# A change to a kernel

A Trainium2 kernel in Tile. Each change is traced through the code before it is run; then its result is given, and at the end why.

## The inputs

From the reference program:

~~~python
D_MODEL = 1024
BATCH = 1
SEQ = 256
DEPTH = 2
MLSTM_HEADS = 4
MLSTM_QK_DIM = 64
MLSTM_V_DIM = 128
MLSTM_CONV = 4
MLSTM_CHUNK = 64
DSA_HEADS = 8
DSA_HEAD_DIM = 64
DSA_LATENT = 128
IDX_HEADS = 8
IDX_DIM = 32
IDX_TOPK_MAX = 256
QUERY_BLOCK = 128
REL_BUCKETS = 32
REL_MAX_DIST = 128
D_FF = 2816
N_EXPERTS = 8
TOP_K = 2
D_FF_EXPERT = 3584
MOE_BLOCK = 256
N_DENSE = (DEPTH + 1) // 2
N_MOE = DEPTH // 2
DN_ALPHA = (2 * DEPTH) ** 0.25
DN_BETA = (8 * DEPTH) ** -0.25
LN_EPS = 1e-5
A_QK = 2 * MLSTM_HEADS * MLSTM_QK_DIM
A_V = MLSTM_HEADS * MLSTM_V_DIM
A_GATE = 2 * MLSTM_HEADS
B_Q = DSA_HEADS * DSA_HEAD_DIM
I_Q = IDX_HEADS * IDX_DIM
PROJ_SIZES = (A_QK, A_V, A_V, A_GATE, B_Q, DSA_LATENT, I_Q, IDX_DIM, IDX_HEADS, D_MODEL, D_MODEL)
D_IN_PROJ = sum(PROJ_SIZES)
kernel_name = 'hybrid_mlstm_dsa_moe_deepnorm'
_drawn_inputs = setup_inputs
def setup_inputs(seed: int = 0) -> dict:
    key = jax.random.key(seed)
    ks = jax.random.split(key, 24)
    nrm = lambda k, shape, sc: jax.random.normal(k, shape, jnp.float32) * sc
    D = D_MODEL
    gate_bias = jnp.stack([nrm(ks[3], (DEPTH, MLSTM_HEADS), 0.1),
                           3.0 + nrm(ks[4], (DEPTH, MLSTM_HEADS), 0.5)], axis=1)
    return {
        'x': nrm(ks[0], (BATCH, SEQ, D), 1.0),
        'w_in': nrm(ks[1], (DEPTH, D, D_IN_PROJ), D ** -0.5),
        'mlstm_conv_w': nrm(ks[2], (DEPTH, MLSTM_CONV, A_QK), MLSTM_CONV ** -0.5),
        'mlstm_gate_bias': gate_bias,
        'mlstm_norm_g': 1.0 + nrm(ks[5], (DEPTH, A_V), 0.02),
        'dsa_kv_norm_g': 1.0 + nrm(ks[6], (DEPTH, DSA_LATENT), 0.02),
        'dsa_w_uk': nrm(ks[7], (DEPTH, DSA_HEADS, DSA_HEAD_DIM, DSA_LATENT), DSA_HEAD_DIM ** -0.5),
        'dsa_w_uv': nrm(ks[8], (DEPTH, DSA_HEADS, DSA_LATENT, DSA_HEAD_DIM), DSA_LATENT ** -0.5),
        'rel_bias': nrm(ks[9], (REL_BUCKETS, DSA_HEADS), 0.5),
        'w_branch_a': nrm(ks[10], (DEPTH, A_V, D), A_V ** -0.5 * DN_BETA),
        'w_branch_b': nrm(ks[11], (DEPTH, B_Q, D), B_Q ** -0.5 * DN_BETA),
        'w_out': nrm(ks[12], (DEPTH, D, D), D ** -0.5 * DN_BETA),
        'ln_g': 1.0 + nrm(ks[13], (DEPTH, 2, D), 0.02),
        'ln_b': nrm(ks[14], (DEPTH, 2, D), 0.02),
        'dense_w_gate': nrm(ks[15], (N_DENSE, D, D_FF), D ** -0.5),
        'dense_w_up': nrm(ks[16], (N_DENSE, D, D_FF), D ** -0.5),
        'dense_w_down': nrm(ks[17], (N_DENSE, D_FF, D), D_FF ** -0.5 * DN_BETA),
        'router_w': nrm(ks[18], (N_MOE, D, N_EXPERTS), D ** -0.5),
        'expert_w_gate': nrm(ks[19], (N_MOE, N_EXPERTS, D, D_FF_EXPERT), D ** -0.5),
        'expert_w_up': nrm(ks[20], (N_MOE, N_EXPERTS, D, D_FF_EXPERT), D ** -0.5),
        'expert_w_down': nrm(ks[21], (N_MOE, N_EXPERTS, D_FF_EXPERT, D), D_FF_EXPERT ** -0.5 * DN_BETA),
    }
def setup_inputs(seed=0):
    import zlib
    import numpy as np
    out = dict(_drawn_inputs(seed))
    spreads = {}
    factors = {'mlstm_norm_g': 8.0, 'dsa_kv_norm_g': 8.0, 'rel_bias': 2.688}
    for name, (base, spread) in spreads.items():
        noise = np.random.default_rng([zlib.crc32(name.encode()), seed]).standard_normal(out[name].shape)
        drawn = base * np.exp(spread * noise) if base else spread * noise
        out[name] = __import__('jax').numpy.asarray(drawn.astype(out[name].dtype))
    for name, factor in factors.items():
        out[name] = (out[name] * factor).astype(out[name].dtype)
    return out
~~~

## The kernel

This version passes the check below. Parts that the changes do not touch are left out, as marked.

~~~python
import math
from contextlib import ExitStack
from functools import partial
import numpy as np
import concourse.bacc as bacc
import concourse.bass as bass
import concourse.tile as _tile
from concourse import mybir
from concourse.bass_utils import run_bass_kernel_spmd as _run
from concourse.masks import make_identity
from concourse._compat import with_exitstack
F32 = mybir.dt.float32
F32R = mybir.dt.float32r
I32 = mybir.dt.int32
U32 = mybir.dt.uint32
AF = mybir.ActivationFunctionType
OP = mybir.AluOpType
AX = mybir.AxisListType
PSUM = bass.MemoryType.PSUM
DRAM = bass.MemoryType.DRAM
D = 1024
S = 256
DEPTH = 2
KT = D // 128
TT = S // 128
NH_A = 4
DV = 128
NH_B = 8
NI = 8
TOPK = min(256, S // 4)
BUCKETS = 32
MAX_DIST = 128
FF = 2816
FFE = 3584
NE = 8
CH = 512
CAPS = (96, 64, 96, 64, 96, 64, 96, 64)
CHUNKS = (1024, 1024, 1024, 512)
NMOE = 14
ALPHA = (2 * DEPTH) ** 0.25
EPS = 1e-5
NEG = -1e30
GONE = -3.0e38
O_QK, O_V, O_O, O_IF, O_BQ, O_BC, O_IQ, O_IK, O_IW, O_GA, O_GB, O_END = (
    0, 512, 1024, 1536, 1544, 2056, 2184, 2440, 2472, 2480, 3504, 4528)
U_SP, U_IQ, U_BQ, U_QK, U_V, U_O, U_GA, U_GB, U_BA, U_BB, U_OUT, U_N = (
    0, 1, 2, 4, 6, 8, 10, 14, 18, 20, 22, 26)
@with_exitstack
def tile_hybrid_decoder(
    ctx: ExitStack,
    tc: _tile.TileContext,
    x: bass.AP,
    xt: bass.AP,
    wmix: bass.AP,
    wkv: bass.AP,
    small: bass.AP,
    normg: bass.AP,
    relb: bass.AP,
    bucket1h: bass.AP,
    lng: bass.AP,
    lnb: bass.AP,
    wdense: bass.AP,
    router: bass.AP,
    experts: bass.AP,
    out: bass.AP,
):
    nc = tc.nc
    order = {"pe": None, "on": False}
    def in_order(f):
        def g(*args, **kw):
            i = f(*args, **kw)
            if order["on"]:
                if order["pe"]:
                    after(i, order["pe"])
                order["pe"] = i
            return i
        return g
    mm = in_order(nc.tensor.matmul)
    transpose = in_order(nc.tensor.transpose)
    cpool = ctx.enter_context(tc.tile_pool(name="cpool", bufs=1))
    wpool = ctx.enter_context(tc.tile_pool(name="wpool", bufs=1))
    xpool = ctx.enter_context(tc.tile_pool(name="xpool", bufs=1))
    psA = ctx.enter_context(tc.tile_pool(name="psA", bufs=4, space=PSUM))
    psB = ctx.enter_context(tc.tile_pool(name="psB", bufs=4, space=PSUM))
    dpool = ctx.enter_context(tc.tile_pool(name="dpool", bufs=1, space=DRAM))
    def phase(name):
        return tc.tile_pool(name=name, bufs=1, reuse_waits="tile")
    before_moe = ExitStack()
    spool = before_moe.enter_context(phase("shared"))
    hpool = before_moe.enter_context(phase("split"))
    def bankA(name, dt=F32):
        return psA.tile([128, 512], dt, tag="A", name=name)
    def bankB(name, dt=F32):
        return psB.tile([128, 512], dt, tag="B", name=name)
    NRAW, NHL, NEND = 4, 4, 2
    ring = {"pool": {"raw": None, "hl": None}, "raw": 0, "hl": 0, "iraw": 0, "ihl": 0, "end": None}
    def extend(pool, raw, hl, hlpool=None, end=None):
        ring.update(pool={"raw": pool, "hl": hlpool or pool}, raw=raw, hl=hl, iraw=0, ihl=0, end=end)
    def pick(kind, shared):
        end = ring["end"] if kind == "raw" else None
        n = ring[kind] + shared + (NEND if end else 0)
        i = ring["i" + kind] % n
        ring["i" + kind] += 1
        if end and i >= n - NEND:
            return end, NEND
        return (ring["pool"][kind], ring[kind]) if i < ring[kind] else (wpool if kind == "raw" else hpool, shared)
    def load(src, name, parts=1, turns=None):
        pool, bufs = pick("raw", NRAW)
        raw = pool.tile([128, 2048], F32, tag="raw", name=f"{name}_r", bufs=bufs)
        w = 2048 // parts
        for p in turns or range(parts):
            d = nc.sync.dma_start(raw[:, p * w:(p + 1) * w], src[:, p * w:(p + 1) * w])
            if ring.get("seq"):
                after(d, ring["seq"])
            if "seq" in ring:
                ring["seq"] = d
        return raw
    class Unit:
        def __init__(self, raw, name, parts=2, eng=None, tiles=None):
            self.raw, self.w, self.eng = raw, 2048 // parts, eng or nc.vector
            self.halves = []
            self.h, self.l = tiles or ([], [])
            for i in range(0 if tiles else 2):
                pool, bufs = pick("hl", NHL)
                self.h.append(pool.tile([128, 1024], F32R, tag="hi", name=f"{name}_h{i}", bufs=bufs))
                self.l.append(pool.tile([128, 1024], F32R, tag="lo", name=f"{name}_l{i}", bufs=bufs))
            if parts == 2:
                self.split(0)
                self.split(1)
        def split(self, p):
            o = p * self.w
            r = self.raw[:, o:o + self.w]
            h = nc.scalar.copy(self.hi(o, self.w), r)
            self.halves.append((h, self.eng.tensor_sub(self.lo(o, self.w), r, self.hi(o, self.w).bitcast(F32))))
        def part(self, tiles, o, n):
            w = 2048 // len(tiles)
            return tiles[o // w][:, o % w:o % w + n]
        def hi(self, o, n):
            return self.part(self.h, o, n)
        def lo(self, o, n):
            return self.part(self.l, o, n)
    def after(later, earlier):
        tc.add_manual_dep(later.ins, earlier.ins.name,
                          mybir.DependencyInfo(mybir.DependencyClass.NoSync, mybir.DependencyReason.DATA),
                          reason="order on one engine")
    def mm3(ps, lh, ll, rh, rl, start, stop):
        mm(ps, lh, rh, start=start, stop=False)
        mm(ps, lh, rl, start=False, stop=False)
        mm(ps, ll, rh, start=False, stop=stop)
    xraw = wpool.tile([128, 2048], F32, tag="raw", name="xt_r", bufs=NRAW)
    first = wpool.tile([128, 2048], F32, tag="raw", name="sp0_r", bufs=NRAW)
    for p in range(4):
        o = slice(p * 512, (p + 1) * 512)
        nc.sync.dma_start(xraw[:, o], xt[:, o])
        nc.sync.dma_start(first[:, o], wmix[0, U_SP][:, o])
    ring["iraw"] = 2
    xres = [xpool.tile([128, D], F32, name=f"xres{tt}") for tt in range(TT)]
    ident = cpool.tile([128, 128], F32, name="ident")
    make_identity(nc, ident)
    identr = cpool.tile([128, 128], F32R, name="identr")
    nc.vector.tensor_copy(identr, ident)
    ones = spool.tile([128, 128], F32, name="ones")
    nc.vector.memset(ones, 1.0)
    onesc = spool.tile([128, 1], F32, name="onesc")
    nc.vector.memset(onesc, 1.0 / 128.0)
    tri = spool.tile([128, 128], F32, name="tri")
    nc.gpsimd.affine_select(tri, ones, pattern=[[1, 128]], compare_op=OP.is_gt, fill=0.0,
                            base=0, channel_multiplier=-1)
    trir = cpool.tile([128, 128], F32R, name="trir")
    nc.vector.tensor_copy(trir, tri)
    onesr = cpool.tile([128, 128], F32R, name="onesr")
    nc.vector.tensor_copy(onesr, ones)
    cmask = spool.tile([128, S], F32, name="cmask")
# ... lines 174 to 176 left out
    nhalf = cpool.tile([128, 4], F32, name="nhalf")
    nc.vector.memset(nhalf, -0.5)
    sel = spool.tile([4, 4, 128], F32, name="sel")
    for h in range(4):
        nc.vector.tensor_copy(sel[:, h, :], ident[0:4, h:h + 1].to_broadcast([4, 128]))
    ones4 = spool.tile([4, S], F32, name="ones4")
    nc.vector.memset(ones4, 1.0)
    iota = cpool.tile([128, 352], F32, name="iota")
    def count_up(dst, pattern, base=0):
        nc.gpsimd.iota(dst, pattern=pattern, base=base, channel_multiplier=0, allow_small_or_imprecise_dtypes=True)
# ... lines 187 to 189 left out
    turnof = cpool.tile([128, NE], F32, name="turnof")
    count_up(turnof.rearrange("p (a b) -> p a b", a=NE // 2), [[1, NE // 2], [NE // 2, 2]], base=-1)
    capof = cpool.tile([128, NE], F32, name="capof")
    count_up(capof.rearrange("p (a b) -> p a b", a=NE // 2), [[0, NE // 2], [-32, 2]], base=96)
    rwb = spool.tile([128, KT, NE + 2], F32, name="rwb")
    rw = rwb[:, :, 0:NE]
    rgb = cpool.tile([128, KT, 2 * NE], F32, name="rgb")
    gbsum = cpool.tile([128, 2 * NE], F32, name="gbsum")
    rlg = cpool.tile([128, TT, NE], F32, name="rlg")
    rm8 = cpool.tile([128, TT, NE], F32, name="rm8")
    rix = cpool.tile([128, TT, NE], U32, name="rix")
    bias_d = dpool.tile([NH_B, 512], F32, name="bias_d")
    t1 = spool.tile([128, NH_B, S], F32, name="t1")
    relt = cpool.tile([BUCKETS, NH_B], F32, name="relt")
# ... lines 204 to 229 left out
    def new_xT():
        return (xpool.tile([128, KT, S], F32R, tag="xTh", name="xTh"),
                xpool.tile([128, KT, S], F32R, tag="xTl", name="xTl"))
    xT = new_xT()
    ufirst = Unit(first, "sp0", 4)
    for p in range(4):
# ... lines 236 to 238 left out
        nc.vector.tensor_sub(xT[1][:, ks], xi, xT[0][:, ks].bitcast(F32))
        ufirst.split(p)
    def rsqrt(pool, var, n, tag):
        b = 2 if n < 64 else 1
        pool = xpool if tag == "ln" else pool
        ve = pool.tile([128, n], F32, tag=f"{tag}e", name=f"{tag}e", bufs=b)
        nc.vector.tensor_scalar(ve, var, EPS, None, op0=OP.add)
        rs = pool.tile([128, n], F32, tag=f"{tag}r", name=f"{tag}r", bufs=b)
        ring["pow"] = nc.gpsimd.tensor_tensor(rs, ve, nhalf[:, :n], op=OP.pow)
        return rs
    def load_ln(l, i, alloc):
        gb = []
        for n, src in (("g", lng), ("b", lnb)):
            t_ = alloc(f"ln{n}{l}{i}")
            nc.gpsimd.dma_start(t_, src[l, i].partition_broadcast(128))
            gb.append(t_)
        return gb
    def add_stats(tt, srcs, st=None):
        st = st or xpool.tile([128, 2, 6], F32, tag="lnst", name="lnst", bufs=2)
        for c, ps in srcs:
            xc = xres[tt][:, c * 512:(c + 1) * 512]
            if ps is not None:
                nc.vector.scalar_tensor_tensor(xc, xc, ALPHA, ps, op0=OP.mult, op1=OP.add)
            nc.vector.bn_stats(st[:, c], xc)
        return st
    def halves(tt):
        return [xres[tt][:, c * 512:(c + 1) * 512] for c in range(2)]
    def moments(st):
        mv = xpool.tile([128, 2], F32, tag="lnmv", name="lnmv", bufs=2)
        nc.vector.bn_aggr(mv, st)
        return mv, rsqrt(None, mv[:, 1:2], 1, "ln")
    def ln_center(tt, mv, gb):
        for c, xc in enumerate(halves(tt)):
            nc.vector.scalar_tensor_tensor(xc, xc, mv[:, 0:1], gb[0][:, c * 512:(c + 1) * 512],
                                           op0=OP.subtract, op1=OP.mult)
    def ln_scale(tt, rs, gb, cs=range(2)):
        for c in cs:
            xc = halves(tt)[c]
            i = nc.vector.scalar_tensor_tensor(xc, xc, rs, gb[1][:, c * 512:(c + 1) * 512], op0=OP.mult, op1=OP.add)
        return i
    def layer_norm(tt, st, gb):
        mv, rs = moments(st)
        ln_center(tt, mv, gb)
        ln_scale(tt, rs, gb)
    def transpose_split(src, dst, tt, name, scale=1.0, gs=None):
        for g in gs or range(src.shape[1] // 512):
# ... lines 285 to 297 left out
    def mixer(l, pool, poolk, xT, vus, ahead):
        xh, xl = xT
        def k4(name, dt=F32):
            return poolk.tile([128, 1024], dt, tag="k4", name=name, bufs=12)
        def proj_steps(ps, u, col):
            for k in range(KT):
                o = k * 256 + col
                mm3(ps, u.hi(o, 128), u.lo(o, 128), xh[:, k], xl[:, k], k == 0, k == KT - 1)
                yield
        def projT(ps, u, col):
            for _ in proj_steps(ps, u, col):
                pass
        def xlhs(i, k, tt):
            return xT[i][:, k, tt * 128:(tt + 1) * 128]
        def proj(pss, us, lhs=xlhs, t_outer=False, tts=range(TT)):
            order = [(a, tt) for tt in tts for a in range(2)] if t_outer else \
                [(a, tt) for a in range(2) for tt in range(TT)]
            for a, tt in order:
                for k in range(4):
                    kk = 4 * a + k
                    wh, wl = us[a].hi(k * 512, 512), us[a].lo(k * 512, 512)
                    mm(pss[tt], lhs(0, kk, tt), wh, start=(kk == 0), stop=False)
                    mm(pss[tt], lhs(0, kk, tt), wl, start=False, stop=False)
                    mm(pss[tt], lhs(1, kk, tt), wh, start=False, stop=(kk == KT - 1))
        def wu(i, name, parts=1):
            return Unit(load(wmix[l, i], f"{name}{l}", parts), f"{name}{l}")
        def values():
            pss = [bankA("pv0"), bankA("pv1")]
            us = [u() for u in vus]
            for tt in range(TT):
                if l and tt:
                    to_T(xT, tt)
                proj(pss, us, t_outer=True, tts=(tt,))
            for tt in range(TT):
                nc.scalar.copy(vt[:, tt, :, 0:DV], pss[tt].rearrange("p (h d) -> p h d", h=4))
        vt = pool.tile([128, TT, 4, DV + 1], F32, name="vt")
# ... lines 334 to 336 left out
        sml = pool.tile([128, 19], F32, name="sml")
# ... lines 338 to 340 left out
        kv = pool.tile([128, 1024], F32, name="kv")
        ukt, uvt = kv[:, 0:512], kv[:, 512:1024]
        ng = pool.tile([128, 512], F32, name="ng")
# ... lines 344 to 346 left out
        ik = pool.tile([128, S], F32, tag="s1", name="ik", bufs=10)
# ... lines 348 to 352 left out
        iwT = pool.tile([NI, S], F32, tag="s1", name="iwT", bufs=10)
        nc.vector.tensor_scalar(iwT, psp[0:NI, 0:S], 1.0 / 16.0, None, op0=OP.mult)
        irow = pool.tile([4, S], F32, tag="s1", name="irow", bufs=10)
        nc.vector.tensor_scalar(irow, psp[32:36, 0:S], gbs[:, 0:1], None, op0=OP.add)
        frow = pool.tile([4, S], F32, tag="s1", name="frow", bufs=10)
# ... lines 358 to 360 left out
        bcs = pool.tile([128, S], F32, tag="s1", name="bcs", bufs=10)
# ... lines 362 to 366 left out
        sq = pool.tile([128, S], F32, tag="s1", name="sq", bufs=10)
        nc.vector.tensor_mul(sq, bcs, bcs)
        iq = pool.tile([128, 2, S], F32, name="iq")
# ... lines 370 to 375 left out
        dg = pool.tile([128, S], F32, tag="s1", name="dg", bufs=10)
# ... lines 377 to 381 left out
        ckv = pool.tile([128, S], F32, tag="s1", name="ckv", bufs=10)
# ... lines 383 to 389 left out
        iw = pool.tile([128, TT, NI], F32, name="iw")
        nc.vector.tensor_copy(iw.rearrange("p t i -> p (t i)"), pt[:, 0:TT * NI])
        bq = k4("bq").rearrange("p (j t) -> p j t", j=4)
        def queries():
            for g in range(2):
                u = wu(U_BQ + g, f"bq{g}")
                ps = bankA(f"pbq{g}")
                for j in range(2):
                    projT(ps[:, j * S:(j + 1) * S], u, j * 128)
                    if j:
                        nc.scalar.copy(bq[:, 2 * g:2 * g + 2].rearrange("p j t -> p (j t)"), ps)
                    yield
# ... lines 402 to 404 left out
        for tt in range(TT):
            n = 128 * (tt + 1)
            cm = cmask[:, S - n:]
            acc = pool.tile([128, n], F32, tag=f"acc{tt}", name=f"acc{tt}", bufs=1)
# ... lines 409 to 416 left out
            for r in range(4):
                rl = pool.tile([128, 2, S], F32, tag="relu", name=f"relu{tt}{r}", bufs=2)
# ... lines 419 to 423 left out
            m8 = pool.tile([128, 8], F32, tag="m8", name="m8", bufs=2)
# ... lines 425 to 428 left out
            smr = pool.tile([128, n], F32R, tag=f"smr{tt}", name=f"smr{tt}", bufs=1)
# ... lines 430 to 455 left out
        for tt in range(TT):
            t_ = pool.tile([128, 512], F32, tag="ag", name=f"ag{tt}", bufs=2)
# ... lines 458 to 461 left out
        def query_keys():
            for g in range(2):
# ... lines 464 to 467 left out
                for j in range(2):
                    jj = 2 * g + j
                    ub = pool.tile([128, S + 3], F32, tag="ub", name=f"ub{jj}", bufs=2)
                    nc.vector.memset(ub[:, 0:3], 0.0)
                    nc.scalar.copy(ub[:, 3:], ps[:, j * S:(j + 1) * S])
                    cv = pool.tile([128, S], F32, tag="cv", name=f"cv{jj}", bufs=2)
# ... lines 474 to 477 left out
                    th = pool.tile([128, S], F32, tag="th", name=f"th{jj}", bufs=2)
# ... lines 479 to 482 left out
        def fill(n):
            for _ in range(n):
                next(qks, None)
        def logits(tt):
            n = 128 * (tt + 1)
            nm = pool.tile([128, NH_B], F32, tag="nm", name=f"nm{tt}", bufs=2)
            sums = pool.tile([128, NH_B], F32, tag="sums", name=f"sums{tt}", bufs=2)
# ... lines 490 to 514 left out
        def weigh(tt, lgs, sums):
# ... lines 516 to 530 left out
            rsum = pool.tile([128, NH_B], F32, tag="rsum", name=f"rsum{tt}", bufs=2)
            nc.vector.reciprocal(rsum, sums)
            return pTs, rsum
        def values_b(tt, pTs, rsum):
# ... lines 535 to 541 left out
            yb = pool.tile([128, 512], F32, tag="yab", name=f"yb{tt}", bufs=2)
# ... lines 543 to 559 left out
        ab = pool.tile([4, S], F32, tag="s1", name="ab", bufs=10)
# ... lines 561 to 563 left out
        lf = pool.tile([4, S], F32, tag="s1", name="lf", bufs=10)
        nc.vector.scalar_tensor_tensor(lf, frow, 0.0, ab, op0=OP.min, op1=OP.subtract)
        Bc = pool.tile([4, S], F32, tag="s1", name="Bc", bufs=10)
        nc.vector.tensor_tensor_scan(Bc, ones4, lf, 0.0, OP.mult, OP.add)
        arow = pool.tile([4, S], F32, tag="s1", name="arow", bufs=10)
        nc.vector.tensor_sub(arow, irow, Bc)
        Mr = pool.tile([4, S], F32, tag="s1", name="Mr", bufs=10)
        nc.vector.tensor_tensor_scan(Mr, ones4, arow, 0.0, OP.mult, OP.max)
        em = pool.tile([4, S], F32, tag="s1", name="em", bufs=10)
# ... lines 573 to 579 left out
        cols = pool.tile([128, TT, 2, 4], F32, name="cols")
        nc.vector.tensor_copy(cols.rearrange("p a b c -> p (a b c)"), pcol[:, 0:16])
        DT0 = k4("DT0").rearrange("p (h t) -> p h t", h=4)
        DT1 = pool.tile([128, 4, 128], F32, name="DT1")
# ... lines 584 to 603 left out
        for h in range(4):
# ... lines 605 to 610 left out
            P = pool.tile([128, S + 128], F32, tag="PTm", name=f"PTm{h}", bufs=4)
# ... lines 612 to 616 left out
        def gates(w, c):
            base = (U_GA if w == "a" else U_GB) + 2 * c
            us = [wu(base, f"g{w}{c}0"), wu(base + 1, f"g{w}{c}1")]
            pss = [bankA(f"pg{w}{c}{tt}") for tt in range(TT)]
            proj(pss, us)
            t_ = k4(f"tg{w}{c}").rearrange("p (t d) -> p t d", t=TT)
            for tt in range(TT):
                nc.scalar.activation(t_[:, tt], pss[tt], AF.Tanh, scale=0.5)
            tg[w, c] = t_
        gates("a", 0)
        for tt in range(TT):
            ya = pool.tile([128, 512], F32, tag="yab", name=f"ya{tt}", bufs=2)
            den = pool.tile([128, 4], F32, tag="den", name=f"den{tt}", bufs=2)
            mv = pool.tile([128, 4, 2], F32, tag="mv", name=f"mv{tt}", bufs=2)
            pn = []
            for g in range(2):
# ... lines 633 to 641 left out
                st = pool.tile([128, 2, 6], F32, tag="gst", name="gst", bufs=2)
# ... lines 643 to 647 left out
            r = pool.tile([128, 4], F32, tag="gr", name="gr", bufs=2)
            nc.vector.reciprocal(r, den)
            vv = pool.tile([128, 4], F32, tag="gv", name="gv", bufs=2)
# ... lines 651 to 653 left out
            rr2 = pool.tile([128, 4], F32, tag="grr", name="grr", bufs=2)
# ... lines 655 to 678 left out
        def merged(c):
            for tt in range(TT):
                transpose_split(mg[tt], mT[tt], None, f"tm{tt}", scale=0.5, gs=(c,))
# ... lines 682 to 701 left out
        if l:
            gbt = xpool.tile([128, KT, S], F32R, tag="xTl", name="lngb").rearrange("p k t -> p (k t)").bitcast(F32)
            gb = load_ln(l, 0, lambda n: gbt[:, (n[2] == "b") * D:(n[2] == "b") * D + D])
        else:
            gb = load_ln(l, 0, k4)
        held = [[bankA(f"pwo{c}{tt}") for tt in range(TT)] for c in range(2)]
        us, sts, xf, pr, mom, copied = [], [], [], [], [], []
        def turn_x(tt, g):
            ps = bankB(f"txr{tt}{g}")
            for j in range(4):
                k = 4 * g + j
                transpose(ps[:, j * 128:(j + 1) * 128], xres[tt][:, k * 128:(k + 1) * 128], ident)
            copied.append(nc.scalar.copy(xf[tt][:, 512 * g:512 * g + 512], ps))
        def route(tt, gs):
# ... lines 716 to 721 left out
            if 1 in gs:
                mv, rs = mom[tt]
                nc.vector.scalar_tensor_tensor(rlg[:, tt], gbsum[:, 0:NE], mv[:, 0:1], pr[tt][:, 0:NE],
                                               op0=OP.mult, op1=OP.add)
# ... lines 726 to 728 left out
        def added(tt, c):
            if c == 0:
                sts.append(xpool.tile([128, 2, 6], F32, tag="lnst", name="lnst", bufs=2))
            add_stats(tt, [(c, held[c][tt])], sts[tt])
        def centered(tt):
            mv, rs = moments(sts[tt])
            mom.append((mv, rs))
            ln_center(tt, mv, gb)
        def meanwhile(q, tt):
            if (q, tt) == (1, 0):
                added(0, 0)
            elif (q, tt) == (3, 0):
                x2 = xpool.tile([128, KT, S], F32R, tag="xTh", name="xf").rearrange("p k t -> p (k t)").bitcast(F32)
                xf.extend(x2[:, t_ * D:(t_ + 1) * D] for t_ in range(TT))
                added(0, 1)
            elif (q, tt) == (1, 1):
# ... lines 745 to 758 left out
        for q, tt in ((0, 0), (0, 1), (1, 0), (2, 0), (3, 0), (1, 1), (2, 1), (3, 1)):
# ... lines 760 to 766 left out
            for k in range(4):
                kk = 4 * a + k
                wh, wl = us[q].hi(k * 512, 512), us[q].lo(k * 512, 512)
                mm(held[c][tt], mT[tt][0][:, kk], wh, start=(kk == 0), stop=False)
                mm(held[c][tt], mT[tt][0][:, kk], wl, start=False, stop=False)
                mm(held[c][tt], mT[tt][1][:, kk], wh, start=False, stop=(kk == KT - 1))
            if l:
                meanwhile(q, tt)
            elif (q, tt) == (3, 0):
                layer_norm(0, add_stats(0, [(c, held[c][0]) for c in range(2)]), gb)
            elif (q, tt) == (2, 1):
                ahead[0].eng = nc.gpsimd
# ... lines 779 to 783 left out
        if l:
            return mom, gb
        layer_norm(1, add_stats(1, [(c, held[c][1]) for c in range(2)]), gb)
        return nxt
    def to_T(xT, tt):
        transpose_split(xres[tt], xT, tt, f"tx{tt}")
    class Lazy:
        def __init__(self, src, name):
            self.src, self.name, self.val, self.eng, self.parts = src, name, None, None, 1
            self.tiles, self.cuts, self.turns = None, None, None
        def __call__(self):
            if self.val is None:
                raw = load(self.src, self.name, self.parts, self.turns)
                cuts = self.cuts or max(2, self.parts)
                self.val = Unit(raw, self.name, cuts, self.eng, self.tiles and self.tiles(self.name))
                if cuts > 2:
                    for p in self.turns or range(cuts):
                        self.val.split(p)
            return self.val
    def ffn_stream(pool, items, between=None):
# ... lines 804 to 817 left out
        def hidden(it, tt):
            width = it["width"]
            h = pool.tile([128, 512], F32, tag="hh", name=f"h{it['name']}{tt}", bufs=len(it["lhs"]))[:, 0:width]
            it["h", tt] = h
            return (nc.scalar.activation(h, it["p", 0, tt], AF.Silu), nc.vector.tensor_mul(h, h, it["p", 1, tt]))
        def turn(it, tt):
            width, h = it["width"], it["h", tt]
            pT = bankA(f"pT{it['name']}{tt}")
            for k in range(width // 128):
                transpose(pT[:, k * 128:(k + 1) * 128], h[:, k * 128:(k + 1) * 128], ident)
            tags, n = (("xeh", "xel"), 3) if it.get("final") else (("hTh", "hTl"), len(it["lhs"]))
            hh, hl = (pool.tile([128, 1024 if it.get("final") else 512], F32R, tag=t, name=f"{t}{it['name']}{tt}",
                                bufs=n)[:, 0:512] for t in tags)
            it["hT", tt] = (hh, hl)
            return (nc.scalar.copy(hh[:, 0:width], pT[:, 0:width]),
                    nc.vector.tensor_sub(hl[:, 0:width], pT[:, 0:width], hh[:, 0:width].bitcast(F32)))
# ... lines 834 to 849 left out
        for it in items:
            ntt, na = len(it["lhs"]), len(it["us"][0])
            late = it["last"] and ntt == 2
            def gate(tt):
                for a in range(na):
                    if it.get("part"):
                        it["part"](a)
                    gate_up(it, 0, tt, a)
                    if prev and (tt, a) == (0, 0):
                        turn(prev, ntt - 1)
            def up(tt):
                for a in range(na):
                    gate_up(it, 1, tt, a)
                    if (tt, a) == (1, 0):
                        turn(it, 0)
                return hidden(it, tt)
            def finish(mid):
                order["on"] = True
                down(prev, 0, 0, (0,))
                end = turn(it, 0)
                down(prev, 0, 0, (1,))
                down(prev, 0, 1)
# ... lines 872 to 878 left out
                for x, y in zip(seq, seq[1:]):
                    for i in range(2):
                        after(y[i], x[i])
            if it.get("pre"):
                it["pre"]()
            if it.get("each"):
                for tt in range(ntt):
                    it["each"](tt)
                    gate(tt)
                    up(tt)
            else:
                for tt in range(ntt):
                    gate(tt)
                if it.get("final"):
                    finish(up(0))
                for tt in range(0 if it.get("final") else ntt):
                    for a in range(len(prev["us"][2]) if prev else 0):
                        if not (late and tt and a):
                            down(prev, tt, a)
                if prev and prev.get("evac"):
                    prev["evac"]()
                for tt in range(0 if it.get("final") else ntt):
                    up(tt)
            if prev and prev.get("post"):
                prev["post"]()
            if not late:
                prev = it
        na = len(it["us"][2])
        if ntt == 2:
            for a in range(na):
                down(it, 0, a)
            turn(it, 1)
            down(prev, 1, 1)
            between(0)
            order["on"] = True
            for c in range(2):
                for a in range(na):
                    down(it, 1, a, cs=(c,))
                if c == 0:
                    between(1)
            order["on"] = False
        else:
            if not it.get("final"):
                turn(it, 0)
            for a in range(0 if it.get("final") else na):
                down(it, 0, a)
        if it.get("evac"):
            it["evac"]((1,) if it.get("final") else (0, 1))
        if it.get("post"):
            it["post"](it.get("final"))
    def dense_items():
        items = []
        o = 0
        widths = [FF % CH] * (FF % CH > 0) + [CH] * (FF // CH)
        for ci, width in enumerate(widths):
            ng = width // 256
            us = [[Lazy(wdense[o + w * ng + i], f"f{'gud'[w]}{ci}{i}") for i in range(ng)] for w in range(3)]
            o += 3 * ng
            items.append(dict(us=us, width=width, name=f"d{ci}", first=ci == 0, last=ci == len(widths) - 1))
        return items
    def dense(l, pool, xT, its, ahead):
        extend(pool, 3, 6)
        gb = load_ln(l, 1, lambda n: pool.tile([128, D], F32, tag="lngb", name=n, bufs=2))
        xh, xl = xT
        lhs = [(lambda k, t=tt: xh[:, k, t * 128:(t + 1) * 128], lambda k, t=tt: xl[:, k, t * 128:(t + 1) * 128])
               for tt in range(TT)]
        pdown = [[bankB(f"pd{tt}{c}") for c in range(2)] for tt in range(TT)]
        items = [dict(it, lhs=lhs, pdown=pdown) for it in its]
        items[0]["each"] = lambda tt: tt and to_T(xT, tt)
        nxt = []
        def normed(tt):
            layer_norm(tt, add_stats(tt, [(c, pdown[tt][c]) for c in range(2)]), gb)
        def between(i):
            if i == 0:
                extend(None, 0, 0)
                normed(0)
            else:
                for u in ahead:
                    u()
                nxt.extend(new_xT())
                to_T(nxt, 0)
        ffn_stream(pool, items, between)
        normed(1)
        after(ahead[-1]().halves[1][1], ring["pow"])
        return nxt
    class Raw:
        def __init__(self, src, name):
            self.src, self.name, self.val = src, name, None
        def __call__(self):
            if self.val is None:
                self.val = load(self.src(), self.name)
            return self.val
    def moe(l, pool, poolw, mom, gb):
        extend(poolw, NMOE, 0)
        ring["seq"] = None
        shp = [128, TT, NE]
        eid = {}
        def slot_units(s, sfx):
            def src(i):
                if s == 0:
                    return experts[0, i]
                if s not in eid:
                    eid[s] = nc.values_load(slot[0:1, s:s + 1], engines=[mybir.EngineType.SP], min_val=0, max_val=NE - 1)
                return experts[bass.ds(eid[s], 1), i].rearrange("o p f -> (o p) f")
            out, i = [], 0
            for w in CHUNKS:
                n = w // 256
                out.append([[Raw(partial(src, i + m * n + j), f"e{'gud'[m]}{sfx}{s}{i + m * n + j}") for j in range(n)]
                            for m in range(3)])
                i += 3 * n
            return out
        units = [slot_units(s, "a") for s in range(NE)]
        for u in units[0][0][0] + units[0][0][1]:
            u()
        io8 = iota[:, 0:NE]
        io8t = io8.rearrange("p (t e) -> p t e", t=1).to_broadcast(shp)
        ms = []
        for j in range(2):
            m = pool.tile(shp, F32, name=f"msk{j}")
            nc.vector.tensor_tensor(m, io8t, rix[:, :, j:j + 1].to_broadcast(shp), op=OP.is_equal)
            ms.append(m)
        Me = pool.tile(shp, F32R, name="Me")
        me = nc.vector.tensor_add(Me, ms[0], ms[1])
        pk = bankB("prank")
        mm(pk[:, 0:NE], trir, Me[:, 0], start=True, stop=True)
        mm(pk[:, NE:2 * NE], onesr, Me[:, 0], start=True, stop=False)
        mm(pk[:, NE:2 * NE], trir, Me[:, 1], start=False, stop=True)
        mm(pk[:, 2 * NE:3 * NE], onesr, Me[:, 0], start=True, stop=False)
        mm(pk[:, 2 * NE:3 * NE], onesr, Me[:, 1], start=False, stop=True)
        rank = pool.tile(shp, F32, name="rank")
        nc.vector.scalar_tensor_tensor(rank, pk[:, 0:2 * NE].rearrange("p (t e) -> p t e", t=TT), 1.0, Me.bitcast(F32),
                                       op0=OP.add, op1=OP.mult)
        ranked = nc.vector.tensor_scalar(rank, rank, -1.0, None, op0=OP.add)
        s0 = ln_scale(0, mom[0][1], gb)
        s1 = ln_scale(1, mom[1][1], gb)
        after(s0, me)
        after(ranked, s1)
        xs = list(xres)
        acc = xpool.tile([128, KT, S], F32R, tag="xTh", name="acc").rearrange("p k t -> p (k t)").bitcast(F32)
        for tt in range(TT):
            xres[tt] = acc[:, tt * D:(tt + 1) * D]
        sq = [128, NE, NE]
        cnt = pool.tile([128, NE], F32, name="cnt")
        key = pool.tile([128, NE], F32, name="key")
        place = pool.tile([128, NE], F32, name="place")
        perm = pool.tile(sq, F32, name="perm")
        tmp = pool.tile([128, TT, NE, NE], F32, name="tmp")
        srank = pool.tile(shp, F32, name="srank")
        slot = pool.tile([128, NE], I32, name="slot")
        Ge = pool.tile(shp, F32, name="Ge")
        over_f = pool.tile([128, 1], F32, name="over_f")
        over_i = pool.tile([128, 1], I32, name="over_i")
        def inner(v):
            return v.rearrange("p (e o) -> p e o", o=1).to_broadcast(sq)
        def outer(v):
            return v.rearrange("p (o e) -> p o e", o=1).to_broadcast(sq)
        def by_slot(dst, v):
            nc.vector.tensor_tensor(tmp[:, 0], perm, outer(v), op=OP.mult)
            nc.vector.tensor_reduce(dst, tmp[:, 0], axis=AX.X, op=OP.add)
        def by_slot2(dst, v):
            sh4 = [128, TT, NE, NE]
            nc.vector.tensor_tensor(tmp, v.rearrange("p t (o e) -> p t o e", o=1).to_broadcast(sh4),
                                    perm.rearrange("p (o s) e -> p o s e", o=1).to_broadcast(sh4), op=OP.mult)
            nc.vector.tensor_reduce(dst, tmp, axis=AX.X, op=OP.add)
        def sort():
            nc.vector.tensor_copy(cnt, pk[:, 2 * NE:3 * NE])
            nc.vector.scalar_tensor_tensor(key, cnt, float(NE), io8, op0=OP.mult, op1=OP.subtract)
            nc.vector.memset(key[:, 0:1], -1.0e6)
            nc.vector.tensor_tensor(tmp[:, 0], outer(key), inner(key), op=OP.is_gt)
            nc.vector.tensor_reduce(place, tmp[:, 0], axis=AX.X, op=OP.add)
            nc.vector.memset(place[:, 0:1], -1.0)
            nc.vector.tensor_tensor(perm, inner(turnof), outer(place), op=OP.is_equal)
            by_slot2(srank, rank)
            by_slot(key, io8)
            nc.vector.tensor_copy(slot, key)
        def weights():
            dl = pool.tile([128, TT, 1], F32, name="dl")
            nc.vector.tensor_sub(dl, rm8[:, :, 1:2], rm8[:, :, 0:1])
            ex = pool.tile([128, TT, 1], F32, name="ex")
            nc.scalar.activation(ex, dl, AF.Exp)
            g0 = pool.tile([128, TT, 1], F32, name="g0")
# ... lines 1060 to 1073 left out
        def window(units, rk, caps, sfx):
            box = [dict() for _ in range(NE)]
            def gather(ss, rk=rk):
                ns = [caps[s] for s in ss]
                tot = sum(ns)
                oh = pool.tile([128, TT, 160 + 384], F32, tag="oh", name=f"oh{sfx}{ss[0]}", bufs=1)
                lo, lt = 0, tot
                for s, n in zip(ss, ns):
# ... lines 1082 to 1088 left out
                    box[s]["x"] = pool.tile([128, KT, 96], F32, tag="xe", name=f"xe{sfx}{s}", bufs=3)
# ... lines 1090 to 1103 left out
            def turn_oh(s):
                box[s]["oht"] = []
                for v in range(2 if caps[s] > 64 else 1):
                    ps = bankA(f"poh{sfx}{s}{v}")
                    for tt in range(TT):
                        transpose(ps[:, tt * 128:(tt + 1) * 128], box[s]["oh"][:, tt, v * 128:(v + 1) * 128], ident)
                    oht = pool.tile([128, S], F32R, tag=f"oht{v}", name=f"oht{sfx}{s}{v}", bufs=2)
                    (nc.vector.tensor_copy if v == 1 else nc.scalar.copy)(oht, ps[:, 0:S])
                    box[s]["oht"].append(oht)
            def tiles(ps, n, w):
                return [(ps[i * n:(i + 1) * n], slice(i * w, (i + 1) * w), (0, i * n)) for i in range(128 // n)]
            def tiled(ts, lhs, rhs, start, stop):
                for ps, cs, at in ts:
                    mm(ps, lhs, rhs[:, cs], start=start, stop=stop, tile_position=at, skip_group_check=True)
            def passes(us, big):
                for j in range(0, len(us), 2):
                    both = (0, 1) if j % 4 == 0 else (1, 0)
                    for i in both if big else (0,):
                        yield i, range(j, min(j + 2, len(us)))
# ... lines 1123 to 1138 left out
            def hidden(s, ci, pg):
                w = CHUNKS[ci]
                hs = []
                for i, p in enumerate(pg):
                    n = w // 2 >> i
                    h = pool.tile([128, 512 >> i], F32, tag=f"h{i}", name=f"h{i}{sfx}{s}{ci}", bufs=1)[:, 0:n]
                    nc.scalar.activation(h, p, AF.Silu)
                    hs.append(h)
                return hs
            def gated(hs, pu):
                for h, p in zip(hs, pu):
                    nc.vector.tensor_mul(h, h, p)
            def turn(s, ci, hs):
                out = []
                for i, h in enumerate(hs):
                    n = h.shape[1]
                    ps = bankA(f"pT{i}{sfx}{s}{ci}")
                    for j in range(n // 128):
                        transpose(ps[:, j * 128:(j + 1) * 128], h[:, j * 128:(j + 1) * 128], ident)
                    t = pool.tile([128, 512 >> i], F32, tag=f"hT{i}", name=f"hT{i}{sfx}{s}{ci}", bufs=2)
                    (nc.vector.tensor_copy if i else nc.scalar.copy)(t[:, 0:n], ps[:, 0:n])
                    out.append(t)
                box[s]["hT"] = out
            def down(s, ci):
                w, us, hT = CHUNKS[ci], units[s][ci][2], box[s]["hT"]
                if ci == 0:
                    box[s]["d"] = [bankB(f"pd{i}{sfx}{s}")[:, 0:512 >> i] for i in range(2 if caps[s] > 64 else 1)]
                for i, js in passes(us, caps[s] > 64):
                    n, per = 64 >> i, w // (256 << i)
                    for b in range(2 * js[0], 2 * js[-1] + 2):
                        c = b % per * 128 + b // per * n
                        tiled(tiles(box[s]["d"][i], n, 8 * n), hT[i][:, c:c + n],
                              us[b // 2]()[:, b % 2 * D:(b % 2 + 1) * D], ci == 0 and b == 0,
                              ci == len(CHUNKS) - 1 and b == w // 128 - 1)
            def lower(dst, ps, hi):
                nc.vector.tensor_sub(dst, ps, hi.bitcast(F32))
            def take(s):
                ys, d = [], box[s]["d"]
                for c in range(2):
                    y = pool.tile([128, 512], F32R, tag=f"y{c}", name=f"y{c}{sfx}{s}", bufs=1)
                    q, r = slice(64 * c, 64 * c + 64), slice(64 - 64 * c, 128 - 64 * c)
                    nc.scalar.copy(y[q], d[0][q])
                    lower(y[r], d[0][q], y[q])
                    ys.append(y)
                if len(d) > 1:
                    y = pool.tile([128, 512], F32R, tag="y2", name=f"y2{sfx}{s}", bufs=1)
                    for i in range(2):
                        nc.scalar.copy(y[:, i * 256:(i + 1) * 256], d[1])
                    for i in range(4):
                        q, r = slice(32 * i, 32 * i + 32), slice(32 * (i ^ 1), 32 * (i ^ 1) + 32)
                        cs = slice(i % 2 * 256, i % 2 * 256 + 256)
                        lower(y[r, cs], d[1][q], y[q, cs])
                    ys.append(y)
                box[s]["y"] = ys
            def scatter(s):
                ys, ts = box[s]["y"], box[s]["oht"]
                for tt in (1, 0):
                    cols = slice(tt * 128, (tt + 1) * 128)
                    pss = [bankA(f"psc{sfx}{s}{tt}{c}") for c in range(2)]
                    for c in range(2):
                        mm(pss[c], ts[0][:, cols], ys[c], start=True, stop=len(ys) == 2)
                    for c in range(2 if len(ys) > 2 else 0):
                        q = slice(64 * c, 64 * c + 64)
                        mm(pss[c], ts[1][q, cols], ys[2][q], start=False, stop=True, tile_position=(64 * c, 0))
                    for c in range(2):
                        xc = xres[tt][:, c * 512:(c + 1) * 512]
                        nc.vector.scalar_tensor_tensor(xc, pss[c], Ge[:, tt, s:s + 1], xc, op0=OP.mult, op1=OP.add)
            last = len(CHUNKS) - 1
            pair = 2 if sum(caps[1:3]) <= 160 else 1
            gather((0,), rank if sfx == "a" else rk)
            if sfx == "a":
                sort()
            prev = None
            for s in range(NE):
                for ci in range(len(CHUNKS)):
                    pg = project(s, ci, 0, mid=(lambda p=prev: turn(*p)) if prev else None)
                    hs = hidden(s, ci, pg)
                    if prev:
                        down(*prev[:2])
                        if prev[1] == last:
                            take(prev[0])
                    pu = project(s, ci, 1)
                    gated(hs, pu)
                    if sfx == "a" and s == 0 and ci == 0:
                        weights()
                    if prev and prev[1] == last:
                        scatter(prev[0])
                    if ci == 1:
                        turn_oh(s)
                    ahead = range(s + 1, min(s + 1 + pair, NE))
                    if ci == last - 1 and s % pair == 0 and ahead:
                        gather(tuple(ahead))
                    prev = (s, ci, hs)
            turn(*prev)
            down(*prev[:2])
            take(NE - 1)
            scatter(NE - 1)
        window(units, srank, CAPS, "a")
        gt = poolw.tile([128, 2048], F32, tag="raw", name="gbt", bufs=NMOE)
        gb = load_ln(l, 1, lambda n: gt[:, 0:D] if n[2] == "g" else gt[:, D:])
        extend(None, 0, 0)
        over = nc.values_load(over_i[0:1, 0:1], min_val=0, max_val=S)
        for i in range(2):
            with tc.If(over > 96 * i):
                rest = pool.tile(shp, F32, name=f"rest{i}")
                nc.vector.tensor_tensor(rest, srank, capof.rearrange("p (t e) -> p t e", t=1).to_broadcast(shp),
                                        op=OP.subtract)
                if i:
                    nc.vector.tensor_scalar(rest, rest, -96.0 * i, None, op0=OP.add)
                window([slot_units(s, f"b{i}") for s in range(NE)], rest, [96] * NE, f"b{i}")
        def store(tt, c):
            return nc.sync.dma_start(out[tt * 128:(tt + 1) * 128, c * 512:(c + 1) * 512], halves(tt)[c])
        moms = [moments(add_stats(tt, [(c, None) for c in range(2)])) for tt in (1, 0)]
        shift = xpool.tile([128, 1], F32, name="shift")
        nc.vector.scalar_tensor_tensor(shift, moms[0][0][:, 0:1], -1.0, moms[0][1], op0=OP.mult, op1=OP.mult)
        for c, xc in enumerate(halves(1)):
            nc.scalar.activation(xc, xc, AF.Identity, bias=shift, scale=moms[0][1])
            if c == 0:
                for i, op in enumerate((OP.mult, OP.add)):
                    nc.gpsimd.tensor_tensor(xc, xc, gb[i][:, 0:512], op=op)
        ln_center(0, moms[1][0], gb)
        for c in range(2):
            ln_scale(0, moms[1][1], gb, (c,))
            stored = store(0, c)
        for i, op in enumerate((OP.mult, OP.add)):
            nc.vector.tensor_tensor(halves(1)[1], halves(1)[1], gb[i][:, 512:], op=op)
        for c in range(2):
            d = store(1, c)
            after(d, stored)
            stored = d
    vus = [[Lazy(wmix[l, U_V + i], f"v{i}{l}") for i in range(2)] for l in range(DEPTH)]
    vus[1][1].eng = nc.gpsimd
    its = dense_items()
    with phase("mix0") as pool, phase("mix0k") as poolk:
        xT = mixer(0, pool, poolk, xT, vus[0], its[0]["us"][0] + its[0]["us"][1])
    with phase("ffn0") as pool:
        xT = dense(0, pool, xT, its, vus[1])
    with phase("mix1") as pool, phase("mix1k") as poolk:
        held = mixer(1, pool, poolk, xT, vus[1], [])
    before_moe.close()
    with phase("moew") as poolw, phase("moe") as pool:
        moe(1, pool, poolw, *held)
def _k256(w):
    k, n = w.shape
    return w.reshape(k // 128, 128, n).transpose(1, 0, 2).reshape(128, -1)
def _cols(w, width):
    k, n = w.shape
    return [_k256(w[:, i:i + width]) for i in range(0, n, width)]
def _half(w):
    out = []
    for i in range(0, w.shape[1], 512):
        for a in range(0, w.shape[0], 512):
            out.append(_k256(w[a:a + 512, i:i + 512]))
    return out
def _pack(x, w_in, mlstm_conv_w, mlstm_gate_bias, mlstm_norm_g, dsa_kv_norm_g, dsa_w_uk, dsa_w_uv, rel_bias,
          w_branch_a, w_branch_b, w_out, ln_g, ln_b, dense_w_gate, dense_w_up, dense_w_down, router_w,
          expert_w_gate, expert_w_up, expert_w_down):
    mix = []
    for l in range(DEPTH):
        w = w_in[l]
        sp = np.zeros((D, 128), w.dtype)
        sp[:, 0:8] = w[:, O_IW:O_GA]
        sp[:, 32:36] = w[:, O_IF:O_IF + 4]
        sp[:, 64:68] = w[:, O_IF + 4:O_BQ]
        sp[:, 96:128] = w[:, O_IK:O_IW]
        us = [_k256(np.concatenate([sp, w[:, O_BC:O_IQ]], axis=1))]
        us += _cols(w[:, O_IQ:O_IK], 256)
        us += _cols(w[:, O_BQ:O_BC], 256)
        us += _cols(w[:, O_QK:O_V], 256)
        us += _half(w[:, O_V:O_O])
        us += _half(w[:, O_O:O_IF])
        us += _half(w[:, O_GA:O_GB])
        us += _half(w[:, O_GB:O_END])
        us += _half(w_branch_a[l])
        us += _half(w_branch_b[l])
        us += _half(w_out[l])
        mix.append(np.stack(us))
    dn = []
    c = 0
    for wd in [FF % CH] * (FF % CH > 0) + [CH] * (FF // CH):
        for w in (dense_w_gate[0], dense_w_up[0]):
            dn += _half(w[:, c:c + wd]) if wd == 512 else _cols(w[:, c:c + wd], 256)
        for a in range(c, c + wd, 256):
            dn.append(_k256(dense_w_down[0, a:a + 256]))
        c += wd
    ex = []
    c = 0
    for wd in CHUNKS:
        for w in (expert_w_gate[0], expert_w_up[0]):
            ex.append(w[:, :, c:c + wd].reshape(NE, -1, 2048 // wd, 128, wd).transpose(0, 1, 3, 2, 4)
                      .reshape(NE, -1, 128, 2048))
        ex.append(expert_w_down[0][:, c:c + wd].reshape(NE, -1, 2, 128, D).transpose(0, 1, 3, 2, 4)
                  .reshape(NE, -1, 128, 2048))
        c += wd
    dist = np.maximum(255 - np.arange(512), 0)
    exact = BUCKETS // 2
    ratio = np.log(np.maximum(dist, 1).astype(np.float32) / np.float32(exact)) / np.float32(
        math.log(MAX_DIST / exact))
    large = np.minimum(exact + (ratio * np.float32(BUCKETS - exact)).astype(np.int32), BUCKETS - 1)
    bucket = np.where(dist < exact, dist, large)
    onehot = (np.arange(BUCKETS)[:, None] == bucket[None, :]).astype(np.float32)
    c = np.ascontiguousarray
    small = np.zeros((DEPTH, 128, 19), np.float32)
    small[:, :, 0] = dsa_kv_norm_g
    small[:, :, 1:17] = mlstm_conv_w.reshape(DEPTH, 4, 4, 128).transpose(0, 3, 2, 1).reshape(DEPTH, 128, 16)
# ... lines 1344 to 1362 left out
def kernel(**inputs):
    arrays = _pack(**{k: np.asarray(v) for k, v in inputs.items()})
    nc = bacc.Bacc("TRN2", target_bir_lowering=False, num_devices=1)
    aps = {k: nc.dram_tensor(k, v.shape, mybir.dt.from_np(v.dtype), kind="ExternalInput").ap()
           for k, v in arrays.items()}
    o = nc.dram_tensor("out_0_dram", (S, D), F32, kind="ExternalOutput").ap()
    with _tile.TileContext(nc) as tc:
        tile_hybrid_decoder(tc, out=o, **aps)
    r = _run(nc, [arrays], core_ids=[0])
    return r.results[0]["out_0_dram"].reshape(1, S, D)
~~~

## The check

Each version is built for the chip and then run in the instruction-level simulator with its race detector on. The run must end, and the outputs must be finite and agree with the reference within bounds. A version can fail by a data race, a semaphore race, a deadlock, NaN or inf, wrong values, a read of memory that it has not written, or a refusal by the build. The simulator fills memory that was never written with NaN and refuses most reads of bytes that still belong to an earlier tile. Tile gives a tile its slot at its first write; tiles of one tag take their slots in the order in which the code first writes them, while other ready work may be reordered; a deadlock over slots is found when the kernel is built. The race detector takes semaphore waits and drains, with what follows from them, as order. Queue order serves between TensorE's matmuls and transposes, except in the row-tile case below; on another engine it does not order a compute instruction's write after an earlier compute instruction's read, whatever the distance. It also counts as data races, when nothing orders them, two engines on one PSUM bank and 32-partition quadrant, reads included; two matmuls from different row tiles of one tiling mode into one bank and quadrant; and two Pool instructions in which different Q7 cores both read or both write the same 16 partitions, the cores being counted from each operand's start partition. A wait on an engine's compute instruction covers its earlier compute instructions. Most reads of SBUF or PSUM bytes last written under another tensor's name are refused, padding included.

## Change 1, to the kernel above

~~~diff
--- before.py
+++ after.py
@@ -36,7 +36,7 @@
 CH = 512
 CAPS = (96, 64, 96, 64, 96, 64, 96, 64)
 CHUNKS = (1024, 1024, 1024, 512)
-NMOE = 14
+NEARLY, NLATE = 7, 7
 ALPHA = (2 * DEPTH) ** 0.25
 EPS = 1e-5
 NEG = -1e30
@@ -86,8 +86,8 @@
     def phase(name):
         return tc.tile_pool(name=name, bufs=1, reuse_waits="tile")
     before_moe = ExitStack()
+    hpool = before_moe.enter_context(phase("split"))
     spool = before_moe.enter_context(phase("shared"))
-    hpool = before_moe.enter_context(phase("split"))
     def bankA(name, dt=F32):
         return psA.tile([128, 512], dt, tag="A", name=name)
     def bankB(name, dt=F32):
@@ -105,7 +105,10 @@
             return end, NEND
         return (ring["pool"][kind], ring[kind]) if i < ring[kind] else (wpool if kind == "raw" else hpool, shared)
     def load(src, name, parts=1, turns=None):
-        pool, bufs = pick("raw", NRAW)
+        turn = ring.get("turns")
+        if turn:
+            turn.append(turn.pop(0))
+        pool, bufs = turn[-1] if turn else pick("raw", NRAW)
         raw = pool.tile([128, 2048], F32, tag="raw", name=f"{name}_r", bufs=bufs)
         w = 2048 // parts
         for p in turns or range(parts):
@@ -968,8 +971,9 @@
             if self.val is None:
                 self.val = load(self.src(), self.name)
             return self.val
-    def moe(l, pool, poolw, mom, gb):
-        extend(poolw, NMOE, 0)
+    def moe(l, pool, poolw, pooll, mom, gb):
+        extend(None, 0, 0)
+        ring["turns"] = [(poolw, NEARLY)] * NEARLY + [(wpool, NRAW)] * NRAW + [(pooll, NLATE)] * NLATE
         ring["seq"] = None
         shp = [128, TT, NE]
         eid = {}
@@ -1234,9 +1238,9 @@
             take(NE - 1)
             scatter(NE - 1)
         window(units, srank, CAPS, "a")
-        gt = poolw.tile([128, 2048], F32, tag="raw", name="gbt", bufs=NMOE)
+        gt = poolw.tile([128, 2048], F32, tag="raw", name="gbt", bufs=NEARLY)
         gb = load_ln(l, 1, lambda n: gt[:, 0:D] if n[2] == "g" else gt[:, D:])
-        extend(None, 0, 0)
+        ring["turns"] = None
         over = nc.values_load(over_i[0:1, 0:1], min_val=0, max_val=S)
         for i in range(2):
             with tc.If(over > 96 * i):
@@ -1276,8 +1280,8 @@
     with phase("mix1") as pool, phase("mix1k") as poolk:
         held = mixer(1, pool, poolk, xT, vus[1], [])
     before_moe.close()
-    with phase("moew") as poolw, phase("moe") as pool:
-        moe(1, pool, poolw, *held)
+    with phase("moe") as pool, phase("moew") as poolw, phase("moel") as pooll:
+        moe(1, pool, poolw, pooll, *held)
 def _k256(w):
     k, n = w.shape
     return w.reshape(k // 128, 128, n).transpose(1, 0, 2).reshape(128, -1)
~~~

### Trace

1. The hunks, in the diff's order.
   - `NMOE = 14` becomes `NEARLY, NLATE = 7, 7`.
   - `hpool` ("split") is opened before `spool` ("shared") on `before_moe`, so the two swap addresses.
   - `load` takes `(pool, bufs)` from `ring["turns"]` when that list is set, and otherwise from `pick`. This touches tag "raw" in `wpool`, `poolw` and `pooll`.
   - `moe` gains `pooll`. `extend(None, 0, 0)` moves to its top, and a list of 18 turns is built.
   - `gt` uses `bufs=NEARLY`, and `ring["turns"] = None` replaces the later `extend`.
   - The pools are opened as moe, moew, moel, where they were moew, moe.
   - No PSUM tile, engine instruction or access pattern changes.

2. Turn list by hand. `turn.append(turn.pop(0))` followed by `turn[-1]` returns the old head.
   - Loads 0 to 6 give `(poolw, 7)`, loads 7 to 10 give `(wpool, 4)`, loads 11 to 17 give `(pooll, 7)`, and load 18 gives `poolw` again.
   - Before the change, `pick` gave 14 + 4 = 18 places: loads 0 to 13 in `poolw` and 14 to 17 in `wpool`.
   - Ring depth is 18 in both versions. If each tag's tiles are released in the order of their loads, load k reuses the slot of load k-18, since each pool gets as many of every 18 loads as its tag has slots (7, 4 and 7).
   - The list holds tuples and each tag always gets one `bufs` value: 7, 4 or 7. `wpool` tag "raw" stays at `NRAW` = 4, as in `xraw` and `first`.

3. Is a load made while `turns` is absent or stale? Before `moe`, `ring.get("turns")` returns None and `pick` runs as it did. `ring` has no "turns" key at its creation, and `.get` tolerates that. After window "a" the value is None, so `pick("raw", 4)` runs with `ring["raw"]` = 0 and `end` = None: n = 4, the test `i < 0` is false, and the result is `(wpool, 4)`. `iraw` was zeroed by the earlier `extend`, and the turns branch never advances it. The windows "b0" and "b1" therefore get the same pool as before. Inside `moe` the printed loads go through `Raw` and none builds a `Unit`, and the None entries of `ring["pool"]` are never used. Closed by `if i < ring[kind] else (wpool ...)`.

4. First trips in `moe`. `for u in units[0][0][0] + units[0][0][1]` makes 8 loads, since a chunk of 1024 has n = 4 units for each of gate and up. Seven land in `poolw`, and the eighth now lands in `wpool`.
   - Could the eighth overwrite a mixer raw still being read? That slot belongs to an earlier "raw" tile of layer 1's mixer, read by `nc.scalar.copy` and `tensor_sub` in `Unit.split`.
   - It is the same tag in the same pool, so the new tile takes its slot only after the old one's release, which depends on all its accessors. Those accessors depend on no MoE load.
   - The wait closes the race, and no cycle forms.

5. Does the SP chain create a hang? In `load`, `after(d, ring["seq"])` orders every MoE load behind the previous one, so load 8 waits behind load 7, which waits for mixer splits.
   - The mixer's own weight loads come earlier in the code. On tag "raw" of `wpool` they are first written before load 7.
   - `values_load` for `eid[s]` on SP waits for `slot`, written in `sort()` from `pk` and, through it, `rix`. Those come from the router, not from later expert loads.
   - For s = 0, `src` returns `experts[0, i]` with no register, so slot 0's 42 loads do not read `slot` themselves. Load 18, in that order a re-use of `poolw` slot 0, waits on the matmuls that read load 0, which are slot 0's gate in chunk 0. Those need the first gather and `x`, not load 18.
   - Per chunk the code holds at most 12 units, with the previous chunk's 4 down units still live: 16 of 18, the same margin as before. No cycle follows.

6. Middle and last trips. Each expert has 3 × (4+4+4+2) = 42 units, so 336 in all.
   - Load 168 is at place 168 mod 18 = 6, the last `poolw` place. In that order it replaces load 150, which is expert 3's unit 24, while load 168 is expert 4's unit 0. Load 150's readers come a full 18 loads earlier in consumption order.
   - Load 335 is at place 11, the first `pooll` slot.

7. `gt` then takes the next `poolw` slot. The last seven `poolw` loads are 324 to 330, so in that order `gt` waits for load 324, expert 7's unit 324 - 294 = 30: an up unit of chunk 2.
   - Could that wait block the Pool queue ahead of something expert 7 needs? The two `nc.gpsimd.dma_start` calls in `load_ln` sit on the Pool queue and wait for those matmuls.
   - In program order they follow all of window "a". With pair = 2 (64 + 96 = 160 ≤ 160), the gathers come at s = 0, 2, 4 and 6, and expert 7's is the one at s = 6.
   - The matmuls on unit 30 need only expert 7's `x` and weights, neither of which waits on `gt`. Later Pool work may wait longer, which costs time only.
   - `gt` is filled whole, g in columns 0 to 1023 and b in 1024 to 2047, before `gb[i]` is read.

8. Space. Each raw tile is 2048 × 4 = 8192 bytes per partition. Before, `poolw` took 14 × 8192 = 114688 bytes; now `poolw` and `pooll` take 57344 each, 114688 together. The pools `moe` and `wpool` keep their sizes. Swapping `spool` and `hpool` leaves the sum during the mixers unchanged. No growth, so space is not a fault.

9. Address overlap. `moe` now starts at the base, where `hpool` lay (4 hi and 4 lo tiles of 4096 bytes, 32768), and the raw pools follow over `spool` and the mixer's pools.
   - Does a small MoE tile such as `Me` or `rank` overwrite a split weight still feeding `mm(held[c][tt], ...)`? These pools come from `phase`, with `reuse_waits="tile"`, so a new tile waits for the tiles whose bytes it takes.
   - The old readers are the mixer's last matmuls and splits. They finish without any MoE result, so the wait is satisfiable.
   - Likewise `rwb` in `spool` may lie under `poolw`. Its printed declaration is local to `before_moe`, and the routing that uses it belongs to the mixer.
   - What lives past `before_moe.close()` is in `cpool`, `xpool` and `wpool`: `ident`, `trir`, `onesr`, `iota`, `nhalf`, `rix`, `rm8`, `turnof` and `capof` are all `cpool` tiles. None was moved by the diff.

10. Could the move expose a read of unwritten bytes? A MoE tile's unwritten part would be NaN or another tile's bytes at either address, so moving the pool creates no such read by itself. Each raw tile is written over all 2048 columns (`parts=1`, w = 2048) before a matmul reads it. The bodies of `gather` and `project` are partly left out, and the diff does not touch them.

11. Pool nesting. `before_moe` closes `spool` then `hpool`, the reverse of opening, after the mix1 pools close; the `with` closes moel, moew, moe. The order is last in, first out throughout. `NMOE` has no remaining use in the printed lines, and the call passes `(1, pool, poolw, pooll, *held)` to `moe(l, pool, poolw, pooll, mom, gb)`.

12. Weighing. No step found a fault. The riskiest new access is load 7 into a `wpool` slot just used by the mixer, together with the MoE tiles lying over `hpool`. The first is closed by the shared "raw" tag with `bufs=NRAW`, the second by `reuse_waits="tile"`. What remains is a slot cycle in the builder, for which steps 5 and 7 give no path. The forecast is a pass.

Verdict before the run: it passes the check (chance of passing: 88 in 100).

### Result

The version passed the check. It also gave the right result on a Trainium2 chip.

## Why change 1 passed

A near version deadlocked:

~~~text
DeadlockException: Deadlock detected!
Tile eub006_r_9948 (needed by I-9823, BassTileConditionalBlock from kernel.py::1245) is waiting for a slot of tag 'raw' of pool 'moew' (bufs=7); only 1 of that tag's slots is held (by gbt_9806), but this control-flow block can't start until as many are free as its body uses.
If the tiles on a line above must be live at the same time, raise bufs= for their tag or give some of them another tag.
  line 1372, in kernel: with _tile.TileContext(nc) as tc:
~~~

From that version to this one:

~~~diff
--- before.py
+++ after.py
@@ -1241,4 +1241,5 @@
         gt = poolw.tile([128, 2048], F32, tag="raw", name="gbt", bufs=NEARLY)
         gb = load_ln(l, 1, lambda n: gt[:, 0:D] if n[2] == "g" else gt[:, D:])
+        ring["turns"] = None
         over = nc.values_load(over_i[0:1, 0:1], min_val=0, max_val=S)
         for i in range(2):
~~~

The change could most easily have broken at the two `with tc.If(over > 96 * i):` blocks. `gt` takes a slot of tag "raw" in `poolw` with `bufs=NEARLY`, which is 7, and is still held after the blocks, because `gb[i]` is read in the final layer norm. If `ring["turns"]` stayed set, every load inside a block would go on rotating through `poolw`, `wpool` and `pooll`, so the block's body would use all 7 "raw" slots of `poolw`.

The near version did exactly that. Its message names tile `eub006_r_9948`, an expert load of window "b0", waiting on tag 'raw' of pool 'moew' (bufs=7), with one slot held by `gbt_9806`. It states the rule: the control-flow block "can't start until as many are free as its body uses". The only line that differs is `ring["turns"] = None`.

With that line `turn` is falsy in `load`, so `pick("raw", NRAW)` runs. `extend(None, 0, 0)` at the top of `moe` left `ring["raw"]` at 0, and so each overflow load goes to `(wpool, 4)`, a tag in which `gt` holds nothing. In the old kernel the `extend(None, 0, 0)` after `gt` gave the same protection.

The address moves rest on `reuse_waits="tile"` and the run.

The trace in hindsight. The forecast was right. Step 3 decided it: after window "a" the loads return to `wpool`. It treated this as a question of stale state and did not connect it with `gt`, which holds a `poolw` slot across the conditional blocks; step 7 followed `gt` only backwards, to the loads before it. Step 12 therefore ranked other accesses as riskiest and missed the place that the near version breaks.

Step 5 is false in "at most 12 units, with the previous chunk's 4 down units still live: 16 of 18": `down(*prev[:2])` runs after the current gate and before up, so up to that point 4 gate and 4 down units are needed, 8 in all, and the two chunks' down units are never needed together. Step 6 is false where it takes load numbers for unit numbers: the loop projects an expert's first gate before the `down` of the previous expert's last chunk, which has 2 units, so with `project` loading its units where it uses them, load 168 is expert 4's unit 2 and load 150 is expert 3's unit 20; the distance of 18 loads stands.

The passes settle the doubts over slot cycles, the moved pools and the first `wpool` load. Steps 5, 6 and 10 leaned on the left-out `project` or `gather`.

To carry over. When a change redirects which pool a load draws from, check which slots of that tag are held across a `tc.If` whose body loads through the same tag, and that the redirection is undone before the block.
